# A change to a kernel

A Trainium2 kernel in raw Bass. Each change is traced through the code before it is run; then its result is given, and at the end why.

## The inputs

From the reference program:

~~~python
D_MODEL = 2048
BATCH = 1
SEQ = 256
DEPTH = 2
CHUNK = 64
NORM_EPS = 1e-6
MLSTM_HEADS = 4
MLSTM_DQK = 128
MLSTM_DV = 256
GATE_SOFTCAP = 15.0
RET_HEADS = 4
RET_DK = 256
RET_DV = 256
ROPE_BASE = 10000.0
GDN_QK_HEADS = 16
GDN_V_HEADS = 32
GDN_DK = 128
GDN_DV = 128
CONV_WIDTH = 4
D_FF = -(-8 * D_MODEL // (3 * 256)) * 256
MLSTM_QK_W = MLSTM_HEADS * MLSTM_DQK
MLSTM_V_W = MLSTM_HEADS * MLSTM_DV
RET_QK_W = RET_HEADS * RET_DK
RET_V_W = RET_HEADS * RET_DV
L0_SPLITS = [MLSTM_QK_W, MLSTM_QK_W, MLSTM_V_W, MLSTM_V_W, 2 * MLSTM_HEADS,
             RET_QK_W, RET_QK_W, RET_V_W, RET_V_W]
L0_IN_W = sum(L0_SPLITS)
L0_MIX_W = MLSTM_V_W + RET_V_W
GDN_QK_W = GDN_QK_HEADS * GDN_DK
GDN_V_W = GDN_V_HEADS * GDN_DV
GDN_CONV_C = 2 * GDN_QK_W + GDN_V_W
L1_SPLITS = [GDN_CONV_C, GDN_V_W, GDN_V_HEADS, GDN_V_HEADS]
L1_IN_W = sum(L1_SPLITS)
kernel_name = 'hybrid_mlstm_retention_gdn_trunk'
_drawn_inputs = setup_inputs
def setup_inputs(seed: int = 0) -> dict:
    key = jax.random.key(seed)
    ks = jax.random.split(key, 32)
    f32 = jnp.float32
    def dense(k, fan_in, fan_out):
        return jax.random.normal(k, (fan_in, fan_out), f32) * (fan_in ** -0.5)
    def gain(k, n):
        return 1.0 + 0.02 * jax.random.normal(k, (n,), f32)
    x = jax.random.normal(ks[0], (BATCH, SEQ, D_MODEL), f32)
    positions = jnp.broadcast_to(jnp.arange(SEQ, dtype=jnp.int32)[None, :], (BATCH, SEQ))
    i_bias = 0.1 * jax.random.normal(ks[1], (MLSTM_HEADS,), f32)
    f_bias = jnp.linspace(3.0, 6.0, MLSTM_HEADS, dtype=f32) + 0.1 * jax.random.normal(ks[2], (MLSTM_HEADS,), f32)
    dt = jnp.exp(jax.random.uniform(ks[3], (GDN_V_HEADS,), f32, minval=math.log(1e-3), maxval=math.log(1e-1)))
    return {
        'x': x,
        'positions': positions,
        'l0_norm_mix': gain(ks[4], D_MODEL),
        'l0_w_in': dense(ks[5], D_MODEL, L0_IN_W),
        'l0_gate_bias': jnp.concatenate([i_bias, f_bias]),
        'l0_mlstm_norm': gain(ks[6], MLSTM_V_W),
        'l0_w_out': dense(ks[7], L0_MIX_W, D_MODEL),
        'l0_norm_ffn': gain(ks[8], D_MODEL),
        'l0_w_gate': dense(ks[9], D_MODEL, D_FF),
        'l0_w_up': dense(ks[10], D_MODEL, D_FF),
        'l0_w_down': dense(ks[11], D_FF, D_MODEL),
        'l1_norm_mix': gain(ks[12], D_MODEL),
        'l1_w_in': dense(ks[13], D_MODEL, L1_IN_W),
        'l1_conv_w': jax.random.normal(ks[14], (CONV_WIDTH, GDN_CONV_C), f32) * (CONV_WIDTH ** -0.5),
        'l1_a_log': jnp.log(jax.random.uniform(ks[15], (GDN_V_HEADS,), f32, minval=1.0, maxval=16.0)),
        'l1_dt_bias': dt + jnp.log(-jnp.expm1(-dt)),
        'l1_gdn_norm': gain(ks[16], GDN_DV),
        'l1_w_out': dense(ks[17], GDN_V_W, D_MODEL),
        'l1_norm_ffn': gain(ks[18], D_MODEL),
        'l1_w_gate': dense(ks[19], D_MODEL, D_FF),
        'l1_w_up': dense(ks[20], D_MODEL, D_FF),
        'l1_w_down': dense(ks[21], D_FF, D_MODEL),
        'final_norm': gain(ks[22], D_MODEL),
    }
def setup_inputs(seed=0):
    import zlib
    import numpy as np
    out = dict(_drawn_inputs(seed))
    spreads = {}
    factors = {'l0_mlstm_norm': 6.029,
     'l0_norm_ffn': 3.506,
     'l1_norm_mix': 3.893,
     'l1_gdn_norm': 6.219,
     'l1_norm_ffn': 14.561,
     'final_norm': 8.017}
    for name, (base, spread) in spreads.items():
        noise = np.random.default_rng([zlib.crc32(name.encode()), seed]).standard_normal(out[name].shape)
        drawn = base * np.exp(spread * noise) if base else spread * noise
        out[name] = __import__('jax').numpy.asarray(drawn.astype(out[name].dtype))
    for name, factor in factors.items():
        out[name] = (out[name] * factor).astype(out[name].dtype)
    return out
~~~

## The kernel

This version passes the check below. Parts that the changes do not touch are left out, as marked.

~~~python
from contextlib import ExitStack
import numpy as np
import concourse.bass as bass
from concourse import mybir
F32 = mybir.dt.float32
F32R = mybir.dt.float32r
I32 = mybir.dt.int32
ALU = mybir.AluOpType
ACT = mybir.ActivationFunctionType
AX = mybir.AxisListType
P = 128
SEQ, D = 256, 2048
M = SEQ // P
KT = D // P
FF = -(-8 * D // (3 * 256)) * 256
FKT = FF // P
NB = 512
# ... lines 18 to 38 left out
CONST_AT = {}
# ... lines 40 to 44 left out
def shape_constants():
    a, b = np.arange(P)[:, None], np.arange(P)[None, :]
    c = np.zeros((P, CONST_W), np.float32)
    def put(name, v):
        lo, hi = CONST_AT[name]
        c[:, lo:hi] = v
# ... lines 51 to 68 left out
PHASES = [("l0a", KT // 2, 4), ("l0b", KT // 2, 2), ("l0c", KT // 2, 8), ("out0", KT // 2, 4), ("gu0", KT // 2, 2 * FF // NB),
          ("dn0", FKT // 2, 4), ("l1p", KT // 2, 2), ("l1q", KT // 2, 2), ("l1r", KT // 2, 12), ("l1z", KT // 2, 8), ("out1", KT, 4),
          ("gu1", KT // 2, 2 * FF // NB), ("dn1", FKT // 2, 4)]
# ... lines 72 to 79 left out
L0_STEPS = (["pos", "sincos"]
            + [f"rot{i}_{s}" for i in range(2 * M) for s in ("mul", "tr", "copy")]
# ... lines 82 to 85 left out
            + [f"mix{g}_{s}" for g in range(2) for s in ("tr", "hi", "lo")]
            + ["r_sq", "r_norm"]
            + [f"mix{g}_{s}" for g in range(2, 4) for s in ("tr", "hi", "lo")])
# ... lines 89 to 112 left out
def build(nc, A, out):
    with ExitStack() as ctx:
# ... lines 115 to 134 left out
        C = {name: const[:, lo:hi] for name, (lo, hi) in CONST_AT.items()}
# ... lines 136 to 145 left out
        KB = 1024
# ... lines 147 to 167 left out
        fT_hi = at(0, [P, FKT, SEQ], F32R)
        fT_lo = at(44 * KB, [P, FKT, SEQ], F32R)
# ... lines 170 to 198 left out
        aux = [ctx.enter_context(nc.psum_tensor(f"aux{i}", [P, 2 * NB], F32)) for i in range(2)]
# ... lines 200 to 224 left out
        fhi_done = sem("fhi_done")
        flo_done = sem("flo_done")
# ... lines 227 to 250 left out
        NORM_OF = {"out0": 1, "dn0": 2, "out1": 3, "dn1": 4}
# ... lines 252 to 256 left out
        def _(sp):
# ... lines 258 to 265 left out
            def phase(name, n_body, lo, hi, cols):
                upb = UPB[name]
                with sp.Fori(lo, hi) as i:
# ... lines 269 to 301 left out
            phase("out0", 2, 0, 2, lambda i: [(A["l0_w_out"], i * 2 * NB + b * NB) for b in range(2)])
            phase("gu0", 2, 0, FF // NB, lambda i: [(A["l0_w_gate"], i * NB), (A["l0_w_up"], i * NB)])
            phase("dn0", 2, 0, 2, lambda i: [(A["l0_w_down"], i * 2 * NB + b * NB) for b in range(2)])
# ... lines 305 to 318 left out
            phase("out1", 2, 0, 2, lambda i: [(A["l1_w_out"], i * 2 * NB + b * NB) for b in range(2)])
            phase("gu1", 2, 0, FF // NB, lambda i: [(A["l1_w_gate"], i * NB), (A["l1_w_up"], i * NB)])
            sp.wait_ge(unit_used, UNIT0["dn1"])
            sp.dma_start(fgain[:], A["final_norm"].rearrange("(a n) -> a n", a=1).to_broadcast([P, D])
                         ).then_inc(consts_in, 16)
            phase("dn1", 2, 0, 2, lambda i: [(A["l1_w_down"], i * 2 * NB + b * NB) for b in range(2)])
# ... lines 325 to 329 left out
        def _(pool):
# ... lines 331 to 360 left out
            keep_x("out0")
            keep_x("dn0")
# ... lines 363 to 371 left out
            keep_x("out1")
            keep_x("dn1")
        @block.tensor
        def _(pe):
            def hi_products(pair, k, hi, lo, slot, kk, first):
                wh = whi[:, slot, kk * NB:(kk + 1) * NB]
                for m in range(M):
                    tok = slice(m * P, (m + 1) * P)
                    nc.tensor.matmul(pair[m], hi[:, k, tok], wh, start=first, stop=False)
                    nc.tensor.matmul(pair[m], lo[:, k, tok], wh, start=False, stop=False)
            def lo_products(pair, k, k_last, hi, slot, kk):
                wl = wlo[:, slot, kk * NB:(kk + 1) * NB]
                for m in range(M):
                    mm = nc.tensor.matmul(pair[m], hi[:, k, m * P:(m + 1) * P], wl, start=False, stop=k_last)
                return mm
            def gemm_block(name, base_u, base_b, hi, lo, slot0, parity, midway=None, fresh=False, between=None):
# ... lines 388 to 390 left out
                for j in range(upb):
# ... lines 392 to 394 left out
                    for kk in range(2):
                        hi_products(pair, 2 * j + kk, hi, lo, slot, kk, j == 0 and kk == 0)
                    pe.wait_ge(lo_done, base_u + (j + 1))
                    for kk in range(2):
                        mm = lo_products(pair, 2 * j + kk, 2 * j + kk == 2 * upb - 1, hi, slot, kk)
                    mm.then_inc(unit_used, 1)
                    if j == 3 and midway is not None:
                        midway()
                    if between is not None:
                        between(slot0 + j)
# ... lines 405 to 411 left out
                    nc.tensor.matmul(o, w_lo, hT_hi[:, k, :], start=False, stop=False)
                    mm = nc.tensor.matmul(o, w_hi, hT_lo[:, k, :], start=False, stop=k == KT - 1)
                mm.then_inc(gw_used, 1)
            def gate_transposes(layer):
                pe.wait_ge(gates_out, layer + 1)
                w = GW[layer]
                for m in range(M):
                    mm = nc.tensor.transpose(aux4[2 + m][:, 0:w], gates_T[layer][0:w, m * P:(m + 1) * P], ident[0:w, 0:w])
                mm.then_inc(gates_tr, 1)
            def transposes(src, dst, n):
                for t in range(n):
                    for m in range(M):
                        mm = nc.tensor.transpose(dst[:, t * SEQ + m * P:t * SEQ + (m + 1) * P],
                                                 src(m, t), ident)
                return mm
            def body(name, i, n_body, hi, lo, midways, fresh=(), between=None):
                for b in range(n_body):
                    upb = UPB[name]
                    gemm_block(name, i * (n_body * upb) + (UNIT0[name] + b * upb),
                               i * (n_body // 2) + (BLOCK0[name] + b) // 2, hi, lo, b * upb, b % 2,
# ... lines 432 to 446 stand in the diff
                    pe.wait_ge(xlo_done, done + 4 + 3)
            def last_x_block(name):
                def between(w):
                    if w == 1:
                        pe.wait_ge(acc_read[1], BLOCK0[name] // 2 + 2)
                        transposes(xs_tile, aux[0], 4).then_inc(xt_ready, 1)
                    if w == 5:
                        pe.wait_ge(xlo_done, 4 * (NORM_OF[name] + 1))
                return between
            def ffn(name, after, n0):
                def tr(i):
                    def f():
                        pe.wait_ge(acc_read[1], i + BLOCK0[name] // 2)
                        if n0 or not isinstance(i, int) or i > 1:
                            pe.wait_ge(flo_done, i + (n0 - 1))
                        transposes(prod_tile, aux[1], 4).then_inc(ft_ready, 1)
                    return f
                body(name, 0, 2, hT_hi, hT_lo, [None, None], between=last_x_block(after))
# ... lines 465 to 472 stand in the diff
                for b in range(2):
                    pe.wait_ge(acc_read[b], blocks // 2)
            def l0_mixer():
                pe.wait_ge(consts_in, 16 * 4)
                for i in range(2 * M):
                    yield
                    l0(f"rot{i}_mul")
                    for t in range(2 * RH):
                        mm = nc.tensor.transpose(aux[i % 2][:, t * P:(t + 1) * P], rot[:, t // 2, t % 2, :], ident)
                    mm.then_inc(l0_step, 1)
                yield
                yield
                projected(6)
                l0("log1p")
                for dst, col in ((aux[0], QM), (aux[1], KM)):
                    mm = transposes(lambda m, t: pr[:, m, col + t * P:col + (t + 1) * P], dst, MH)
                mm.then_inc(l0_step, 1)
                for h in range(RH):
                    yield
                    l0("m_trc" if h == 0 else f"r{h - 1}_o_copy")
# ... lines 493 to 543 left out
                nc.tensor.matmul(aux4[3][:, 0:64], C["after"], la, start=True, stop=True).then_inc(gate_step, 1)
# ... lines 545 to 666 left out
                        gdone(g, mm)
                yield
            pe.wait_ge(first_in, 16 * 2)
            for n in range(4):
                pe.wait_ge(x_in[n], 16)
                if n == 3:
                    pe.wait_ge(xlo_done, 1)
                transposes(lambda m, t: x[:, m, n * NB + t * P:n * NB + (t + 1) * P], first_xt[n], 4).then_inc(xt_ready, 1)
            pe.wait_ge(xlo_done, 3)
            body("l0a", 0, 2, hT_hi, hT_lo, [None, None], fresh=(0, 1),
                 between=lambda w: pe.wait_ge(xlo_done, 4) if w == 5 else None)
            body("l0a", 1, 2, hT_hi, hT_lo, [None, None])
            gate_products(0)
            mixer = l0_mixer()
            pe.wait_ge(gates_out, 1)
            body("l0b", 0, 2, hT_hi, hT_lo, [None, None], between=lambda w: l0_slots(mixer, w))
            l0("rot3_copy")
            gate_transposes(0)
            body("l0c", 0, 8, hT_hi, hT_lo, [None] * 8, between=lambda w: l0_slots(mixer, w + 16))
            for _ in mixer:
# ... lines 687 to 694 stand in the diff
                if w == 4:
                    gate_transposes(1)
                if w == GATES_AT:
                    gdn_gates()
            body("l1p", 0, 2, hT_hi, hT_lo, [None] * 2, between=last_x_block("dn0"))
            body("l1q", 0, 2, hT_hi, hT_lo, [None] * 2, between=between_q)
            pe.wait_ge(gate_step, GATE_AT["sums_exp"])
            with pe.Fori(0, ROUNDS - 1) as r:
                mixer = gdn(r)
                body("l1r", r, 4, hT_hi, hT_lo, [None] * 4, between=lambda w: next(mixer, None))
                for _ in mixer:
                    pass
            def o_transposes(n):
                r = O_ORDER[n]
                pe.wait_ge(gated, 2 * r + 2)
                if n:
                    pe.wait_ge(o_lo, 2 * n)
                for g in range(2):
                    transposes(lambda m, t: o_z[r][:, m, (4 * g + t) * P:(4 * g + t + 1) * P], aux[g], 4).then_inc(o_tr, 1)
            def after_unit(w):
                next(mixer, None)
                if w in O_SLOTS:
                    if w == O_SLOTS[0]:
                        pe.wait_ge(gdn_step, (ROUNDS - 1) * GDN_N + GDN_AT[f"o{M - 1}_norm"])
                    o_transposes(O_SLOTS.index(w))
            mixer = gdn(ROUNDS - 1)
            body("l1z", 0, 8, hT_hi, hT_lo, [None] * 8, between=after_unit)
# ... lines 722 to 729 stand in the diff
                upb = UPB[name]
                for b in range(n_body):
                    for j in range(upb):
                        w = b * upb + j
                        s = w % SLOTS
                        act.wait_ge(raw_in[s], i * (n_body * upb // SLOTS * 16) + 16 * ((UNIT0[name] + w) // SLOTS + 1))
                        if not (isinstance(i, int) and i * n_body * upb + UNIT0[name] + w < SLOTS):
                            act.wait_ge(unit_used, i * (n_body * upb) + (UNIT0[name] + w - SLOTS + 1))
                        nc.scalar.activation(whi[:, s, :], wraw[:, s, :], ACT.Copy).then_inc(hi_done, 1)
                        hook(i, b, j)
            def gate_hi(layer):
                act.wait_ge(gw_in, 16 * (layer + 1))
                nc.scalar.activation(gw_hi[layer][:], gw_raw[layer][:], ACT.Copy).then_inc(gw_hi_done, 1)
            def gates_copy(layer):
                act.wait_ge(gw_used, layer + 1)
                w = GW[layer]
                nc.scalar.activation(gates_T[layer][0:w, :], aux4[2][0:w, 0:SEQ], ACT.Copy).then_inc(gates_out, 1)
            def copy_out(name, n, parity, dst, func=ACT.Copy):
                act.wait_ge(unit_used, n * UPB[name] + (UNIT0[name] + UPB[name]))
                for m in range(M):
                    a = nc.scalar.activation(dst(m), acc[parity][:, m, :], func, scale=rstd[:, m:m + 1])
                return a.then_inc(acc_read[parity], 1)
            def root(norm):
                act.wait_ge(mean_done, norm + 1)
                nc.scalar.activation(rms[:], mean[:], ACT.Sqrt, bias=epsc[:, 0:1], scale=1.0 / D).then_inc(rms_done, 1)
                act.wait_ge(rstd_done, norm + 1)
            def x_block(norm, n, src):
                k = n + 4 * norm
                for m in range(M):
                    a = nc.scalar.activation(aux[1][:, m * NB:(m + 1) * NB], src(m), ACT.Square,
                                             accum_out=ssq[:, m, bass.ds(n, 1)])
                if norm < 4:
                    act.wait_ge(xt_ready, k + 1)
                    xt = aux[0] if norm else first_xt[n]
                    for t in range(4):
                        a = nc.scalar.activation(hT_hi[:, bass.ds(n * 4 + t, 1), :].rearrange("p a b -> p (a b)"),
# ... lines 766 to 774 stand in the diff
                        act.wait_ge(acc_read[1 - b], i + (BLOCK0[name] // 2 + b))
                        x_block(norm, n, lambda m: xs[:, m, :])
                body(name, 0, 2, hook)
                with act.Fori(1, 2) as i:
                    body(name, i, 2, hook)
            def last_x_block(name):
                act.drain()
                act.wait_ge(acc_read[1], BLOCK0[name] // 2 + 2)
                x_block(NORM_OF[name], 3, lambda m: xs[:, m, :])
            def ffn(name, after, n0):
                def f_hi(i):
                    act.wait_ge(ft_ready, i + n0)
                    nc.scalar.activation(fT_hi[:, bass.ds(i * 4 - 4, 4), :].rearrange("p a b -> p (a b)"), aux[1][:, :], ACT.Copy
                                         ).then_inc(fhi_done, 1)
                def hook(i, b, j):
                    first = isinstance(i, int) and i == 0
                    if first and b == 0 and j == 3:
                        last_x_block(after)
                    if first and b == 0 and j == 4:
                        root(NORM_OF[after])
                    if b == 1 and j == 3:
                        if not (first and n0 == 0):
                            act.wait_ge(acc_read[1], i + BLOCK0[name] // 2)
                        copy_out(name, i * 2, 0, lambda m: sg[:, m, :], ACT.Silu)
                    if b == 0 and j == 7 and not first:
                        f_hi(i)
# ... lines 801 to 807 stand in the diff
                act.drain()
                act.wait_ge(x_in[n], 16)
                x_block(0, n, lambda m: x[:, m, n * NB:(n + 1) * NB])
            def l0(name):
                act.wait_ge(l0_step, L0_AT[name])
            def done(a):
                a.then_inc(l0_step, 1)
            def head_squares(base, h, to):
                for m in range(M):
                    nc.scalar.activation(aux4[1][:, m * 256:(m + 1) * 256], pr[:, m, base + h * 256:base + (h + 1) * 256],
                                         ACT.Square, accum_out=gate_t[:, 9, to + h * 2 + m:to + h * 2 + m + 1])
            def head_rms(at):
                act.drain()
                return nc.scalar.activation(gate_t[:, 9, 8:16], gate_t[:, 9, at:at + 8], ACT.Sqrt, bias=epsc[:, 0:1], scale=1.0 / 256)
            def l0_mixer():
                l0("pos")
                done(nc.scalar.activation(cs[:].rearrange("p a b c -> p (a b c)"), ang[:].rearrange("p a b c -> p (a b c)"), ACT.Sin))
                for i in range(2 * M):
                    yield
                    l0(f"rot{i}_tr")
# ... lines 828 to 878 left out
            def hook_a(i, b, j):
                first = isinstance(i, int) and i == 0 and b == 0
                if first and j == 1:
                    root(0)
                if j == 3 and not first:
                    pr_out("l0a", i, b)
            def hook_b(i, b, j):
                if b == 0 and j == 1:
                    gates_copy(0)
                if j == 3:
                    pr_out("l0a" if b == 0 else "l0b", 1 if b == 0 else 0, 2 if b == 0 else 1)
                l0_slots(mixer, b * UPB["l0b"] + j - AHEAD)
            def hook_c(i, b, j):
                if j == 3:
                    pr_out("l0b" if b == 0 else "l0c", 0, 2 if b == 0 else b)
                l0_slots(mixer, 16 + b * UPB["l0c"] + j - AHEAD)
            body("l0a", 0, 2, hook_a)
            gate_hi(0)
            body("l0a", 1, 2, hook_a)
            mixer = l0_mixer()
            body("l0b", 0, 2, hook_b)
            body("l0c", 0, 8, hook_c)
            pr_out("l0c", 0, 8)
            act.drain()
# ... lines 903 to 910 stand in the diff
                nc.scalar.activation(gate_t[:, 2, :], gate_t[:, 2, :], ACT.Exp, scale=-1.0)
                nc.scalar.activation(gate_t[:, 8, 0:32], gate_t[:, 8, 0:32], ACT.Exp)
                nc.scalar.activation(gate_t[:, 0, :], gate_t[:, 0, :], ACT.Sigmoid).then_inc(gate_step, 1)
                yield
                act.wait_ge(gate_step, GATE_AT["sums"])
                nc.scalar.activation(gate_t[:, 4, :], aux4[2][:, 0:64], ACT.Exp)
                nc.scalar.activation(gate_t[:, 5, :], aux4[3][:, 0:64], ACT.Exp).then_inc(gate_step, 1)
            def gdn(r):
                def at(name):
                    act.wait_ge(gdn_step, r * GDN_N + GDN_AT[name])
                def done(a):
                    a.then_inc(gdn_step, 1)
                def gat(g, name):
                    act.wait_ge(group_step[g], r * GROUP_N + GROUP_AT[name])
                flat = lambda t: t.rearrange("p a b -> p (a b)")
                conv_out = (qkT[:, 0:4], qkT[:, 4:8], vT[:, 0:4], vT[:, 4:8])
                def silu(b):
                    act.wait_ge(conv_sum, r * 4 + (b + 1))
                    nc.scalar.activation(flat(conv_out[b]), flat(conv_out[b]), ACT.Silu).then_inc(conv_silu, 1)
                def roots():
# ... lines 931 to 1007 left out
            def hook_p(i, b, j):
                if b == 0 and j == 3:
                    last_x_block("dn0")
# ... lines 1011 to 1042 left out
                    act.wait_ge(o_stored, 16 * (ROUNDS - 1))
                    for r in range(ROUNDS - 1):
                        act.dma_start(o_z[r][:], o_dram[:, r * HV * GD:(r + 1) * HV * GD].rearrange("(m p) n -> p m n", p=P)
                                      ).then_inc(o_loaded[r], 16)
                if w - AHEAD in O_SLOTS:
                    o_split(O_SLOTS.index(w - AHEAD))
            body("l1p", 0, 2, hook_p)
            act.wait_ge(xs_copied, 8)
            body("l1q", 0, 2, hook_q)
            qkv_out("l1q", 1, 1, 3)
            with act.Fori(0, ROUNDS - 1) as r:
                mixer = gdn(r)
                body("l1r", r, 4, hook_r)
                for _ in range(AHEAD + 1):
                    next(mixer)
                qkv_out("l1r", r * 4 + 3, 3, 3)
                for _ in mixer:
                    pass
            mixer = gdn(ROUNDS - 1)
            body("l1z", 0, 8, hook_z)
# ... lines 1063 to 1070 stand in the diff
        def _(dve):
            V = nc.vector
            def body(name, i, n_body, hook):
                upb = UPB[name]
                for b in range(n_body):
                    for j in range(upb):
                        w = b * upb + j
                        s = w % SLOTS
                        if name in ("l1r", "l1z"):
                            if w in POOL_UNITS:
                                hook(i, b, j)
                                continue
                            if w == POOL_UNITS[-1] + 1:
                                dve.wait_ge(lo_done, i * (n_body * upb) + (UNIT0[name] + w))
                        dve.wait_ge(hi_done, i * (n_body * upb) + (UNIT0[name] + w + 1))
                        if not (isinstance(i, int) and i * n_body * upb + UNIT0[name] + w < SLOTS):
                            dve.wait_ge(unit_used, i * (n_body * upb) + (UNIT0[name] + w - SLOTS + 1))
                        V.tensor_tensor(wlo[:, s, :], wraw[:, s, :], whi[:, s, :].bitcast(F32), ALU.subtract).then_inc(lo_done, 1)
                        hook(i, b, j)
            def gate_lo(layer):
                dve.wait_ge(gw_hi_done, layer + 1)
                V.tensor_tensor(gw_lo[layer][:], gw_raw[layer][:], gw_hi[layer][:].bitcast(F32), ALU.subtract
                                ).then_inc(gw_lo_done, 1)
            def recip(norm):
                dve.wait_ge(rms_done, norm + 1)
                V.reciprocal(rstd[:], rms[:]).then_inc(rstd_done, 1)
                dve.drain()
            def x_lo(norm, n):
                dve.wait_ge(xhi_done, n + (4 * norm + 1))
                xt = aux[0] if norm else first_xt[n]
                if norm < 4:
                    for t in range(4):
                        a = V.scalar_tensor_tensor(
                            hT_lo[:, bass.ds(n * 4 + t, 1), :].rearrange("p a b -> p (a b)"),
                            xt[:, t * SEQ:(t + 1) * SEQ], gains[:, norm, bass.ds(n * 4 + t, 1)],
                            hT_hi[:, bass.ds(n * 4 + t, 1), :].rearrange("p a b -> p (a b)").bitcast(F32),
                            op0=ALU.mult, op1=ALU.subtract)
# ... lines 1108 to 1114 stand in the diff
                    if not (norm == 1 and isinstance(n, int) and n == 0):
                        dve.wait_ge(xs_copied, n + 4 * (norm - 1))
                    dve.wait_ge(xhi_done, n + 4 * norm)
                    V.tensor_tensor(xs[:], acc[parity][:, :, :], x[:, :, bass.ds(n * NB, NB)], ALU.add
# ... lines 1119 to 1124 stand in the diff
                    if j == 7:
                        x_lo(norm, i * 2 + (b - 1))
                body(name, 0, 2, hook)
                with dve.Fori(1, 2) as i:
                    body(name, i, 2, hook)
                def last_x_block(j):
                    if j == 1:
                        add(3, 1)
                    if j == 3:
                        x_lo(norm, 3)
                        mean_square()
                    if j == 4:
                        recip(norm)
                return last_x_block
            def ffn(name, after, last_x_block, n0):
                norm = NORM_OF[after]
                def up(i):
                    dve.wait_ge(acc_read[0], i + BLOCK0[name] // 2)
                    dve.wait_ge(unit_used, i * (2 * UPB[name]) + UNIT0[name])
                    if isinstance(i, int) and i == 1:
                        dve.wait_ge(xs_copied, 4 * norm)
                    else:
                        dve.wait_ge(ft_ready, i + (n0 - 1))
                    for m in range(M):
                        a = V.scalar_tensor_tensor(prod[:, m, :], acc[1][:, m, :], rstd[:, m:m + 1], sg[:, m, :],
                                                   op0=ALU.mult, op1=ALU.mult)
                    a.then_inc(acc_read[1], 1)
                def f_lo(i):
                    dve.wait_ge(fhi_done, i + n0)
                    V.tensor_tensor(fT_lo[:, bass.ds(i * 4 - 4, 4), :].rearrange("p a b -> p (a b)"), aux[1][:, :],
                                    fT_hi[:, bass.ds(i * 4 - 4, 4), :].rearrange("p a b -> p (a b)").bitcast(F32), ALU.subtract
                                    ).then_inc(flo_done, 1)
                def hook(i, b, j):
                    first = isinstance(i, int) and i == 0
                    if first and b == 0:
                        last_x_block(j)
                    if b == 0 and not first:
                        if j == 3:
                            up(i)
                        if j == 7:
                            f_lo(i)
                body(name, 0, 2, hook)
# ... lines 1167 to 1174 stand in the diff
                dve.drain()
                V.reciprocal(z, z)
                dve.drain()
                V.tensor_tensor(z, z, y, ALU.mult)
                dve.drain()
                V.tensor_tensor(z2, z, z, ALU.mult)
                dve.drain()
                V.tensor_scalar(p, z2, 1.0 / 15, None, ALU.mult)
                for k in (13, 11, 9, 7, 5, 3):
                    dve.drain()
                    V.scalar_tensor_tensor(p, p, 1.0 / k, z2, op0=ALU.add, op1=ALU.mult)
                dve.drain()
                V.scalar_tensor_tensor(p, p, 1.0, z, op0=ALU.add, op1=ALU.mult)
                dve.drain()
                V.tensor_scalar(dst, p, 2.0, None, ALU.mult)
                dve.drain()
            V.memset(epsc[:, 0:1], EPS)
            V.memset(epsc[:, 1:2], GD * EPS).then_inc(eps_set, 1)
            dve.wait_ge(first_in, 16 * 2)
            for n in range(4):
# ... lines 1195 to 1206 left out
            def head_norm(base, gate_col, row):
                V.reciprocal(col(6, 16, 24), col(9, 8, 16))
                dve.drain()
                for h in range(4):
                    for m in range(M):
                        y = pr[:, m, base + h * 256:base + (h + 1) * 256]
                        s = col(6, 16 + 2 * h + m, 17 + 2 * h + m)
                        other = row[:, h * 256:(h + 1) * 256] if row is not None else pr[:, m, gate_col + h * 256:gate_col + (h + 1) * 256]
                        a = V.scalar_tensor_tensor(y, y, s, other, op0=ALU.mult, op1=ALU.mult)
                if row is not None:
# ... lines 1217 to 1223 left out
                V.tensor_scalar(d_rows[:, 0, :], C["after"], lf[0], None, ALU.mult)
                V.tensor_scalar(d_rows[:, 1, :], C["ones"], lf[1], None, ALU.mult)
                V.tensor_scalar(d_rows[:, 2, :], C["after"], lf[1], None, ALU.mult)
# ... lines 1227 to 1332 left out
                                            col(6, 6 + m, 7 + m), None, ALU.mult)
                    done(a)
                yield
                l0("m_sq")
                head_norm(VM, OM, mnorm[:])
                for g in range(4):
                    if g == 2:
                        yield
                        l0("r_sq")
                        head_norm(VR, GR, None)
                    yield
                    l0(f"mix{g}_hi")
                    done(V.tensor_tensor(flat2(mixT_lo[:, 4 * g:4 * g + 4, :]), aux[g % 2][:, :],
                                         flat2(mixT_hi[:, 4 * g:4 * g + 4, :]).bitcast(F32), ALU.subtract))
            body("l0a", 0, 2, lambda i, b, j: recip(0) if b == 0 and j == 1 else None)
            gate_lo(0)
            body("l0a", 1, 2, nothing)
            mixer = l0_mixer()
            body("l0b", 0, 2, lambda i, b, j: l0_slots(mixer, b * UPB["l0b"] + j - AHEAD))
            body("l0c", 0, 8, lambda i, b, j: l0_slots(mixer, 16 + b * UPB["l0c"] + j - AHEAD))
# ... lines 1353 to 1360 stand in the diff
                for m in range(M):
                    mm = slice(32 * m, 32 * m + 32)
                    V.tensor_scalar(gate_t[:, 0, mm], aux4[2 + m][:, 0:32], rstd[:, m:m + 1], None, ALU.mult)
                    V.scalar_tensor_tensor(gate_t[:, 1, mm], aux4[2 + m][:, 32:64], rstd[:, m:m + 1], gate_t[:, 8, 32:64],
                                           op0=ALU.mult, op1=ALU.add)
                dve.drain()
                a_pre = gate_t[:, 1, :]
                V.scalar_tensor_tensor(gate_t[:, 2, :], a_pre, -1.0, a_pre, op0=ALU.mult, op1=ALU.max).then_inc(gate_step, 1)
                yield
                dve.wait_ge(gate_step, GATE_AT["exp"])
                log1p(gate_t[:, 3, :], gate_t[:, 2, :], 64)
                V.scalar_tensor_tensor(gate_t[:, 3, :], a_pre, 0.0, gate_t[:, 3, :], op0=ALU.max, op1=ALU.add)
                dve.drain()
                for m in range(M):
                    mm = slice(32 * m, 32 * m + 32)
                    a = V.scalar_tensor_tensor(gate_t[:, 1, mm], gate_t[:, 3, mm], -1.0, gate_t[:, 8, 0:32], op0=ALU.mult, op1=ALU.mult)
                a.then_inc(gate_step, 1)
                yield
                dve.wait_ge(gate_step, GATE_AT["sums_exp"])
                V.memset(gate_t[:, 2:4, :], 0.0)
# ... lines 1381 to 1452 left out
                        gdone(g, V.tensor_tensor(lam[g][:], all_heads(C["after"]), per_head(1, c, g), ALU.mult))
# ... lines 1454 to 1533 left out
                if w >= AHEAD:
                    next(mixer, None)
                if w - AHEAD in O_SLOTS:
                    o_split(O_SLOTS.index(w - AHEAD))
            body("l1p", 0, 2, lambda i, b, j: last_x_block(j) if b == 0 else None)
            gates = gdn_gates()
            def hook_q(i, b, j):
                w = b * UPB["l1q"] + j
                if w == 0:
                    gate_lo(1)
                if w in (GATES_AT - 4, GATES_AT - 2, GATES_AT + AHEAD + 1):
                    next(gates, None)
            body("l1q", 0, 2, hook_q)
            with dve.Fori(0, ROUNDS - 1) as r:
                mixer = gdn(r)
                body("l1r", r, 4, hook_r)
                for _ in mixer:
                    pass
            mixer = gdn(ROUNDS - 1)
            body("l1z", 0, 8, hook_z)
# ... lines 1554 to 1561 stand in the diff
            dve.wait_ge(consts_in, 16 * 5)
            for m in range(M):
                V.scalar_tensor_tensor(x[:, m, :], x[:, m, :], rstd[:, m:m + 1], fgain[:], op0=ALU.mult, op1=ALU.mult
                                       ).then_inc(epi_step, 1)
WEIGHTS = ["x", "l0_w_in", "l0_gate_bias", "l0_mlstm_norm", "l0_w_out", "l0_w_gate", "l0_w_up", "l0_w_down",
           "l1_w_in", "l1_a_log", "l1_dt_bias", "l1_gdn_norm", "l1_w_out", "l1_w_gate", "l1_w_up", "l1_w_down",
           "final_norm"]
def layout(inputs):
    arrays = {f"in_{name}": np.ascontiguousarray(inputs[name]) for name in WEIGHTS}
    gains = [np.asarray(inputs[n]).reshape(KT, P).T for n in ("l0_norm_mix", "l0_norm_ffn", "l1_norm_mix", "l1_norm_ffn")]
    arrays["in_gains"] = np.ascontiguousarray(np.concatenate(gains, 1))
    conv = np.asarray(inputs["l1_conv_w"]).reshape(CW, -1, P)
    arrays["in_conv"] = np.ascontiguousarray(conv.transpose(2, 1, 0).reshape(P, -1))
    arrays["in_positions"] = np.ascontiguousarray(np.asarray(inputs["positions"]).reshape(M, P).T)
    arrays["in_shape_constants"] = shape_constants()
    return arrays
def kernel(**inputs):
    import concourse.bacc as bacc
    from concourse.bass_utils import run_bass_kernel_spmd
    nc = bacc.Bacc("TRN2", target_bir_lowering=False, num_devices=1)
# ... lines 1582 to 1588 left out
~~~

## The check

Each version is built for the chip and then run in the instruction-level simulator with its race detector on. The run must end, and the outputs must be finite and agree with the reference within bounds. A version can fail by a data race, a semaphore race, a deadlock, NaN or inf, wrong values, a read of memory that it has not written, or a refusal by the build. The simulator fills memory that was never written with NaN and refuses most reads of bytes that still belong to an earlier tile. The race detector takes semaphore waits and drains, with what follows from them, as order. Queue order serves between TensorE's matmuls and transposes, except in the row-tile case below; on another engine it does not order a compute instruction's write after an earlier compute instruction's read, whatever the distance. It also counts as data races, when nothing orders them, two engines on one PSUM bank and 32-partition quadrant, reads included; two matmuls from different row tiles of one tiling mode into one bank and quadrant; and two Pool instructions in which different Q7 cores both read or both write the same 16 partitions, the cores being counted from each operand's start partition. A wait on an engine's compute instruction covers its earlier compute instructions. Most reads of SBUF or PSUM bytes last written under another tensor's name are refused, padding included.

## Change 1, to the kernel above

~~~diff
--- before.py
+++ after.py
@@ -432,15 +432,16 @@
                                midways[b], b in fresh, between)
             xs_tile = lambda m, t: xs[:, m, t * P:(t + 1) * P]
             prod_tile = lambda m, t: prod[:, m, t * P:(t + 1) * P]
-            def residual_phase(name, hi, lo, transposed):
+            def residual_phase(name, hi, lo, transposed, last_f=None, last_f_in=None):
                 done = 4 * (NORM_OF[name] - 1)
+                f_units = lambda w: last_f_in() if last_f_in is not None and w == FKT // 2 - 3 else None
                 def xt(i, b):
                     def f():
                         pe.wait_ge(acc_read[1 - b], i + (BLOCK0[name] // 2 + b))
                         pe.wait_ge(xlo_done, i * 2 + (done + b + 3))
                         transposes(xs_tile, aux[0], 4).then_inc(xt_ready, 1)
                     return f if transposed else None
-                body(name, 0, 2, hi, lo, [None, xt(0, 1)])
+                body(name, 0, 2, hi, lo, [last_f, xt(0, 1)], between=f_units)
                 with pe.Fori(1, 2) as i:
                     body(name, i, 2, hi, lo, [xt(i, 0), xt(i, 1)])
                 if transposed:
@@ -465,8 +466,7 @@
                 body(name, 1, 2, hT_hi, hT_lo, [tr(1), None])
                 with pe.Fori(2, FF // NB) as i:
                     body(name, i, 2, hT_hi, hT_lo, [tr(i), None])
-                tr(FF // NB)()
-                pe.wait_ge(flo_done, n0 + FF // NB)
+                return tr(FF // NB), lambda: pe.wait_ge(flo_done, n0 + FF // NB)
             def l0(name):
                 pe.wait_ge(l0_step, L0_AT[name])
             def projected(blocks):
@@ -687,8 +687,8 @@
                 pass
             l0("mix3_lo")
             residual_phase("out0", mixT_hi, mixT_lo, True)
-            ffn("gu0", "out0", 0)
-            residual_phase("dn0", fT_hi, fT_lo, True)
+            last_f = ffn("gu0", "out0", 0)
+            residual_phase("dn0", fT_hi, fT_lo, True, *last_f)
             def between_q(w):
                 if w == 2:
                     gate_products(1)
@@ -722,8 +722,8 @@
             o_transposes(3)
             pe.wait_ge(o_lo, 8)
             residual_phase("out1", oT_hi, oT_lo, True)
-            ffn("gu1", "out1", FF // NB)
-            residual_phase("dn1", fT_hi, fT_lo, False)
+            last_f = ffn("gu1", "out1", FF // NB)
+            residual_phase("dn1", fT_hi, fT_lo, False, *last_f)
         @block.scalar
         def _(act):
             def body(name, i, n_body, hook):
@@ -766,9 +766,11 @@
                                                  xt[:, t * SEQ:(t + 1) * SEQ], ACT.Copy,
                                                  scale=gains[:, norm, bass.ds(n * 4 + t, 1)])
                 a.then_inc(xhi_done, 1)
-            def residual_phase(name):
+            def residual_phase(name, last_f=None):
                 norm = NORM_OF[name]
                 def hook(i, b, j):
+                    if last_f is not None and isinstance(i, int) and b == 0 and j == 7:
+                        last_f()
                     if j == 7 and not (b == 0 and isinstance(i, int) and i == 0):
                         n = i * 2 + (b - 1)
                         act.drain()
@@ -801,7 +803,7 @@
                 body(name, 0, 2, hook)
                 with act.Fori(1, FF // NB) as i:
                     body(name, i, 2, hook)
-                f_hi(FF // NB)
+                return lambda: f_hi(FF // NB)
             act.wait_ge(first_in, 16 * 2)
             act.wait_ge(eps_set, 1)
             for n in range(4):
@@ -903,8 +905,8 @@
             for _ in mixer:
                 pass
             residual_phase("out0")
-            ffn("gu0", "out0", 0)
-            residual_phase("dn0")
+            last_f = ffn("gu0", "out0", 0)
+            residual_phase("dn0", last_f)
             def gdn_gates():
                 act.wait_ge(l1_const, 16 * 4)
                 act.wait_ge(gate_step, GATE_AT["raw"])
@@ -1063,8 +1065,8 @@
             z_out(7)
             o_split(3)
             residual_phase("out1")
-            ffn("gu1", "out1", FF // NB)
-            residual_phase("dn1")
+            last_f = ffn("gu1", "out1", FF // NB)
+            residual_phase("dn1", last_f)
             last_x_block("dn1")
             root(4)
         @block.vector
@@ -1108,7 +1110,7 @@
                     a.then_inc(xlo_done, 1)
             def mean_square():
                 V.tensor_reduce(mean[:], ssq[:], AX.X, ALU.add).then_inc(mean_done, 1)
-            def residual_phase(name):
+            def residual_phase(name, last_up=None, last_f=None):
                 norm = NORM_OF[name]
                 def add(n, parity):
                     dve.wait_ge(unit_used, n * UPB[name] + (UNIT0[name] + UPB[name]))
@@ -1119,6 +1121,10 @@
                                     ).then_inc(acc_read[parity], 1)
                 def hook(i, b, j):
                     if b == 0 and isinstance(i, int) and i == 0:
+                        if last_f is not None and j == 3:
+                            last_up()
+                        if last_f is not None and j == 7:
+                            last_f()
                         return
                     if j == 3:
                         add(i * 2 + (b - 1), (b + 1) % 2)
@@ -1167,8 +1173,7 @@
                 body(name, 1, 2, hook)
                 with dve.Fori(2, FF // NB) as i:
                     body(name, i, 2, hook)
-                up(FF // NB)
-                f_lo(FF // NB)
+                return lambda: up(FF // NB), lambda: f_lo(FF // NB)
             def log1p(dst, y, w):
                 z, z2, p = (gate_t[:, k, 0:w] for k in (5, 6, 7))
                 V.tensor_scalar(z, y, 2.0, None, ALU.add)
@@ -1353,8 +1358,8 @@
             for _ in mixer:
                 pass
             last_x_block = residual_phase("out0")
-            ffn("gu0", "out0", last_x_block, 0)
-            last_x_block = residual_phase("dn0")
+            last_f = ffn("gu0", "out0", last_x_block, 0)
+            last_x_block = residual_phase("dn0", *last_f)
             def gdn_gates():
                 dve.wait_ge(l1_const, 16 * 4)
                 dve.wait_ge(gates_tr, 2)
@@ -1554,8 +1559,8 @@
             gate(7)
             o_split(3)
             last_x_block = residual_phase("out1")
-            ffn("gu1", "out1", last_x_block, FF // NB)
-            last_x_block = residual_phase("dn1")
+            last_f = ffn("gu1", "out1", last_x_block, FF // NB)
+            last_x_block = residual_phase("dn1", *last_f)
             for j in (1, 3, 4):
                 last_x_block(j)
             dve.wait_ge(xs_copied, 16)
~~~

### Trace

1. Hunks in order.
- PE `residual_phase`: new `last_f` as midway of block 0 (aux[1], prod, ft_ready), and `f_units`, a flo_done wait at w == FKT//2 - 3.
- PE `ffn`: the tail transposes and the final flo_done wait are returned instead of issued.
- PE calls for dn0 and dn1: pass the pair.
- ACT `residual_phase`: `last_f()` at i = 0, b = 0, j = 7. ACT `ffn` returns `f_hi(FF // NB)` (aux[1] to fT_hi, fhi_done). Calls for dn0 and dn1 follow.
- DVE `residual_phase`: `last_up()` at j = 3, `last_f()` at j = 7 of the first block. DVE `ffn` returns `up` and `f_lo` (acc[1], sg, prod, aux[1], fT_lo, acc_read[1], flo_done). Calls follow.

2. Numbers. FF = 22·256 = 5632, FKT = 44, FF // NB = 11. UNIT0: out0 112, gu0 144, dn0 144 + 176 = 320. BLOCK0: gu0 18, dn0 40. UPB is 8 for gu0 and 22 for dn0. The tail index is i = 11, and its f tile is `bass.ds(i * 4 - 4, 4)` = k 40..43.

3. Python forms. `return lambda: up(FF // NB), lambda: f_lo(FF // NB)` parses as a tuple of two lambdas, since a lambda body stops at the comma. PE returns (f, lambda). ACT returns one lambda, passed without a star. All match the parameters. For out0 and out1 the defaults are None, so `f_units` yields None and the midway list is as before.

4. Does PE read f tiles before they are written? Unit j reads k = 2j and 2j+1. On entering dn0, the last flo_done wait is from `tr(10)`: i + (n0 - 1) = 9, so k 0..35 are ready. Units 0..3 read k 0..7. At j = 3 the midway `tr(11)` waits flo_done >= 10, giving k up to 39; units 18 and 19 read 36..39 later. After unit 19, `between(slot0 + j)` has w = 19 = 22 - 3 and waits flo_done >= 11. Units 20 and 21 read k 40..43. f_lo waits fhi_done, so fT_hi is covered too. In block 1, w runs from 22 to 43, so 19 is not met again, and everything is already ready. The off-by-one closes exactly.

5. Does `tr(11)` see the right prod? It waits acc_read[1] >= 11 + 9 = 20. DVE `up(i)` raises it to 9 + i, so `up(11)` makes it 20. The next increment is `add(1, 1)` on DVE, later in that queue, so no other increment can meet the wait first.

6. `up(11)` at DVE dn0 j = 3: waits acc_read[0] >= 20, reached by ACT's `copy_out` in gu0 i = 10, b = 1, j = 3; unit_used >= 11·16 + 144 = 320, the last gu0 unit; ft_ready >= 10, from `tr(10)`, which protects prod from being overwritten while it is transposed. rstd is rewritten only by the next `recip`, in l1p. sg is next written in gu1.

7. Is acc[1] held too long? dn0 block 0 uses parity 0, hence acc[0], freed at acc_read[0] = 20. Block 1 writes acc[1] only after PE has passed `tr(11)` in its own queue, and that wait covers both m reads of `up(11)`. So even without the left-out lines at the top of `gemm_block`, the order for acc[1] holds. acc[0] and acc[1] are separate tensors, so DVE reading acc[1] while PE fills acc[0] shares no bank.

8. aux[1] as PE's target at j = 3: its previous readers are ACT `f_hi(10)` and DVE `f_lo(10)`. The latter waits for the former, and PE waits flo_done >= 10. ACT's read at j = 7 waits ft_ready >= 11. DVE's read waits fhi_done >= 11, so ACT and DVE do not read the two banks together. The transposes fall inside acc[0]'s open group, but the Trainium skill's PSUM page confines bit clearing to the bank written, and aux[1] is another bank.

9. The next writer of aux[1] is ACT's Square in `x_block`, at b = 1, j = 7. It is preceded by `act.drain()` and `acc_read[1 - b]` >= 0 + 20 + 1 = 21 on acc_read[0]. That increment comes from DVE `add(0, 0)` at b = 1, j = 3, issued after `f_lo(11)`, and a wait covers earlier instructions. DVE's read of aux[1] is therefore finished. ACT's own earlier read is closed by the drain.

10. Might xs share bytes with prod or sg? The i == 1 arm waiting on xs_copied hints at that; the placement lines are left out. The worst case is tested: `add(0, 0)` writes xs after waiting unit_used >= 0·22 + 320 + 22 = 342. Unit 21 completes after PE's transposes of prod at j = 3, and those waited for `up(11)`. So both the PE read of prod and the DVE read of sg precede the write, even though DVE queue order alone would not suffice.

11. Deadlock walk. SLOTS is left out; it must divide 16 and 44 for the raw_in arithmetic, so it is at most 4.
- DVE reaches j = 3 with hi_done >= 324 and slots freed by PE units before 3. `up(11)` needs nothing from dn0.
- PE finishes unit 3 (lo_done 324), gets acc_read[1] = 20, transposes, and ft_ready becomes 11.
- ACT at w = 7 with 4 slots waits unit_used >= 324; unit 3's increment is issued before the midway. With 2 slots it would need 326, and units 4 and 5 need only hi and lo already issued by ACT and DVE. Then `f_hi(11)` runs.
- DVE j = 7: lo(7), then fhi_done 11, then flo_done 11.
- PE blocks for it only after unit 19, by which time ACT and DVE have no dependence on units past 19 to get beyond w = 7. No cycle.

12. The Fori trip of dn0 (i = 1) has a loop value, not an int. The ACT guard `isinstance(i, int)` and the DVE guard with `i == 0` keep the tail from repeating; PE passes `[xt(i, 0), xt(i, 1)]` with no `between`.

13. dn1: n0 = 11. `tr(11)` waits flo_done >= 21, ACT ft_ready >= 22, DVE ft_ready >= 21 and fhi_done >= 22, the between waits 22. BLOCK0 is gu1 72 and dn1 94, so acc_read[1] is 36 + 11 = 47, matching dn1's 94 // 2. `transposed=False` gives midways [last_f, None], and the Squares still follow acc_read[0] >= 48 from `add`.

14. Do DMAs land on bytes that now live longer? fgain is loaded at unit_used >= UNIT0["dn1"]. `up(11)` and `tr(11)` already ran after that value was reached, before this change as well, so that load gains no new overlap with prod, sg or aux. Other SP and Pool loads during dn0 sit in left-out lines and are not judged.

15. Weighing. No printed line gives a failure. The riskiest new access is PE reading fT k 40..43 inside dn0, closed by the flo_done wait at w = 19. Next is the Square into aux[1], closed by acc_read[0] >= 21 and the drain. The remaining doubt is a left-out load ordered only by an early dn0 unit count. The forecast is a pass.

Verdict before the run: it passes the check (chance of passing: 89 in 100).

### Result

The version failed with a data race.

~~~text
PsumBankConflict: PSUM bank conflict (core 0): DVE READ(aux1) and the earlier Activation READ(aux1) both use PSUM bank 6, partitions 0-31, and nothing orders them: the earlier instruction is Activation instruction #1226 and engine DVE is only synchronized with Activation instructions through #1225.
Prior Instruction I-15666 : ACT Activation out=[dt.float32r@arena26_75_set:R[Activation_tmp_15664][[11264, 128], [1, 1024]]] in=[dt.float32@aux1_set:[[1024, 128], [1, 1024]], 0, 1, 0] func=ActivationFunctionType.Copy  update:S[fhi_done]++1
Current Instruction I-18687 : DVE TensorTensor wait:S[fhi_done]>=12 out=[dt.float32r@arena27_76_set:[[11264, 128], [1, 1024]]] in=[dt.float32@aux1_set:[[1024, 128], [1, 1024]], dt.float32@arena26_75_set:[[11264, 128], [1, 1024]]] op=AluOpType.subtract  update:S[flo_done]++1
~~~

## Trying a fix

The DVE line is `f_lo(1)` of gu1: 1 + 11 gives fhi_done >= 12. The Activation line is gu1's `f_hi(i)`, whose looped tile gives the register-held output. DVE's hi_done wait likely covers the preceding whi copy, #1225, but not #1226. gu0 owes 11 increments, 10 in its Fori and one tail, so 12 should need #1226; an extra one came earlier. The only changed line able to supply it is ACT's residual guard, which tests `isinstance(i, int)` without `i == 0`, unlike DVE's. The one-trip `act.Fori(1, 2)` likely hands over an int 1, contrary to step 12, so `last_f()` ran again in dn0, also overwriting fT_hi k 40..43 from a stale aux[1]. The repair must issue the tail once; restricting the producer does so for dn0 and dn1, whereas raising waits would keep the overwrite.

~~~diff
--- before.py
+++ after.py
@@ -770,5 +770,5 @@
                 norm = NORM_OF[name]
                 def hook(i, b, j):
-                    if last_f is not None and isinstance(i, int) and b == 0 and j == 7:
+                    if last_f is not None and isinstance(i, int) and i == 0 and b == 0 and j == 7:
                         last_f()
                     if j == 7 and not (b == 0 and isinstance(i, int) and i == 0):
~~~

With `i == 0` in the guard, fhi_done stands at 11 after dn0, so the wait for 12 in gu1 needs its own `f_hi(1)` and orders both reads of aux1. The stale write to fT_hi also goes. The patch adds no wait and no storage. What remains is a fault of the moved tail in dn1 or in left-out lines, and the inference about the one-trip loop; both weigh little. Chance of passing: 90 in 100.

The patched version passed the check.

The pass confirms that `last_f()` must be held to i == 0, and so that the one-trip loop passes the ACT type test; no `Fori` code is printed. The patched version was not run on a chip. The patch cures the fault, adds no wait and gives up no overlap: the tail still runs inside the down phase's first block. The same line serves dn1, whose extra call no run tested alone. Nothing else printed needs mending.

## Why change 1 failed

The deciding rule is that a wait for at least a count orders DVE after the intended copy only if the increments posted before that copy's own fall short of the count; one surplus increment among them lets later waits on that semaphore pass a copy early. Before the change the tail `f_hi(FF // NB)` stood outside any hook, after gu0's `Fori`, so it ran once whatever value a one-trip loop hands over.

A chip would be harmed. By the second dn0 pass, `aux[1]` holds Squares from `x_block`, and the duplicate copies them over fT_hi tiles that this pass's units 20 and 21 still multiply (consequence not run). The Trainium skill's PSUM page also says that a ScalarE read and a VectorE read of one bank and quadrant at the same time raise PSUM_COLLISION and mostly return wrong data.

The trace in hindsight. Step 12 failed: "The Fori trip of dn0 (i = 1) has a loop value, not an int." No printed line says what `Fori(1, 2)` yields. Step 1 had already misread the new line: it put ACT's `last_f()` "at i = 0, b = 0, j = 7", though the guard never tests the value of `i`. Step 12 also lumped two different guards together: DVE's `b == 0 and isinstance(i, int) and i == 0` is safe either way, while ACT's new one is safe only if the assumption holds.

The next ACT condition, `if j == 7 and not (b == 0 and isinstance(i, int) and i == 0)`, tests the value as well. In it and in DVE's guard, `i == 0` would be redundant if only the first pass gave ints. Recounting fhi_done with the ACT guard taken twice would have exposed the risk.

Step 13 took over the unduplicated fhi_done counts, and step 15's "No printed line gives a failure" is false, since the guard is printed and its reasons do not touch this risk. The slot, bank and acc_read arithmetic of steps 4 to 9 stands for the first pass.

To carry over. When work is moved into a hook shared by a peeled first pass and a `Fori` pass, compare its guard with the neighbouring guards and recount the semaphore as if a one-trip loop variable were a plain int. A type test alone does not prove that the work runs once.
